# A change to a kernel

A Trainium2 kernel in raw Bass. Each change is traced through the code before it is run; then its result is given, and at the end why.

## The inputs

From the reference program:

~~~python
D_MODEL = 1024
BATCH = 1
SEQ = 128
DEPTH = 2
DEC_BATCH = 1
DEC_SEQ = 512
PAST_LEN = 128
GRID_W = 64
BLOCK = 128
A_HEADS = 8
A_KV_HEADS = 2
A_HEAD_DIM = 64
WINDOW = 128
B_HEADS = 4
B_DK = 128
B_DV = 128
CHUNK = 64
SHORT_CONV = 3
C_HEADS = 8
C_Q_LORA = 384
C_KV_LORA = 256
C_NOPE = 128
C_ROPE = 64
C_V = 128
D_FF = 2816
FFN_CONV = 3
ROPE_BASE = 10000.0
EPS = 1e-6
N_MOD = 6
A_Q = A_HEADS * A_HEAD_DIM
A_KV = A_KV_HEADS * A_HEAD_DIM
B_QK = B_HEADS * B_DK
B_VW = B_HEADS * B_DV
B_CONV_CH = 2 * B_QK + B_VW
EVEN_IN = A_Q + 2 * A_KV + B_CONV_CH + B_VW + 4 * B_HEADS
EVEN_OUT = A_Q + B_VW
ODD_IN = C_Q_LORA + C_KV_LORA + C_ROPE
kernel_name = "hybrid_diffusion_prefix_trunk_step"
~~~

The reference program's inputs, by name, type and shape:

~~~text
x_prompt: float32 [1, 128, 1024]
x_sample: float32 [1, 512, 1024]
cache_attn_k: float32 [1, 1, 128, 2, 64]
cache_attn_v: float32 [1, 1, 128, 2, 64]
state_delta_fwd: float32 [1, 1, 4, 128, 128]
state_delta_bwd: float32 [1, 1, 4, 128, 128]
cache_mla_ckv: float32 [1, 1, 128, 256]
cache_mla_kpe: float32 [1, 1, 128, 64]
c: float32 [1, 1024]
c_ctx: float32 [1024]
w_mod: float32 [2, 1024, 6144]
b_mod: float32 [2, 6144]
norm_pre: float32 [2, 2, 1024]
norm_post: float32 [2, 2, 1024]
ffn_w_up: float32 [2, 1024, 5632]
ffn_conv: float32 [2, 3, 5632]
ffn_w_down: float32 [2, 2816, 1024]
ev_w_in: float32 [1, 1024, 2832]
ev_conv: float32 [1, 3, 1536]
ev_a_log: float32 [1, 2, 4]
ev_dt_bias: float32 [1, 2, 4]
ev_sink: float32 [1, 8]
ev_out_norm: float32 [1, 128]
ev_w_out: float32 [1, 1024, 1024]
od_w_in: float32 [1, 1024, 704]
od_q_norm: float32 [1, 384]
od_kv_norm: float32 [1, 256]
od_w_q_up: float32 [1, 384, 1536]
od_w_kv_up: float32 [1, 256, 2048]
od_w_out: float32 [1, 1024, 1024]
~~~

## The kernel

This version passes the check below. Parts that the changes do not touch are left out, as marked.

~~~python
from contextlib import ExitStack
import numpy as np
import concourse.bass as bass
from concourse import mybir
ALU = mybir.AluOpType
ACT = mybir.ActivationFunctionType
AX_X = mybir.AxisListType.X
F32 = mybir.dt.float32
F32R = mybir.dt.float32r
P = 128
D = 1024
KD = D // P
PROMPT, SAMPLE, PAST = 128, 512, 128
P0, S0 = 1, 130
TW = 644
# ... lines 16 to 18 left out
NT = len(TILES)
# ... lines 20 to 25 left out
FCH = D_FF // P
FH = FCH // 2
# ... lines 28 to 32 left out
V_FCONV, V_BMOD = 128, 392
(C_ID, C_ONES, C_SWAP, C_TRIU, C_TRIL) = range(5)
C_AMASK, C_COS, C_SIN = 5, 9, 13
C_PAIR = 17
C_LEVEL = 18
N_CONST = C_LEVEL + 2 * LEVELS
# ... lines 39 to 76 left out
def build(nc, a, outs):
# ... lines 78 to 87 left out
    def S(name):
        if name not in sems:
            sems[name] = stack.enter_context(nc.semaphore(name))
        return sems[name]
# ... lines 92 to 96 left out
        before = NORMS[:[name for name, _, _ in NORMS].index(tag)]
# ... lines 98 to 123 left out
    def region(n):
        o = at[0]
        at[0] += al(n)
        return o
    def place(name, shape, off, dt=F32):
        return nc.alloc_sbuf_tensor_at(name, [P] + shape, dt, offset=BASE + 4 * off)
    R_X = region(KD * TW)
    R_H = region(2 * KD * TW)
    R_G = region(2 * al(FH * TW))
    R_F = region(KD * TW)
    R_RAW = region(2 * KMAX * P)
    R_W = region(4 * KMAX * P)
    R_CONST = region(17 * P)
    R_DC = region((N_CONST - 17) * P)
    R_VC = region(512)
# ... lines 139 to 145 stand in the diff
    Hh = place("h_hi", [KD, TW], R_H, F32R)
    Hl = place("h_lo", [KD, TW], R_H + KD * TW, F32R)
    Gh = place("g_hi", [FH, TW], R_G, F32R)
    Gl = place("g_lo", [FH, TW], R_G + al(FH * TW), F32R)
    F = place("f_t", [KD, TW], R_F)
# ... lines 151 to 153 left out
    CT = place("consts", [N_CONST, P], R_CONST)
    VC = place("vec_cols", [512], R_VC)
    MOD = [place(f"mod{l}", [96], R_MOD + 96 * l) for l in range(2)]
# ... lines 157 to 159 left out
    def tslot(name, i, shape=None):
        return place(name, shape or [TW], R_T + i * al(TW))
    SQ = [tslot("sq0", 0), tslot("sq1", 1)]
    ACC = tslot("sq_sum", 2)
    RST = tslot("rstd", 3)
    TN = [tslot("scaled0", 4), tslot("scaled1", 5), tslot("scaled2", 2)]
    U = [tslot("u0", 0), tslot("u1", 1)]
# ... lines 167 to 178 stand in the diff
    QKV = place("qkv_b", [12, TW], R_G + 6 * TW)
    SG = place("silu_gate", [4, TW], R_G + 18 * TW)
    AB = tslot("ab_rows", 4)
    KTOK = place("k_tok", [NT, 4, P], R_F)
    VTOK = place("v_tok", [NT, 4, P], R_F + NT * 4 * P)
    gate_at = [R_T + 5 * al(TW)]
    def gate(name, n):
        o = gate_at[0]
        gate_at[0] += al(n)
        assert gate_at[0] <= R_T + 6 * al(TW)
# ... lines 189 to 201 left out
    def hslot(name, i, dt=F32):
        return place(name, [4, P], R_H + 512 * i, dt)
# ... lines 204 to 211 left out
    UU = [hslot(f"u_tok{c}", 9 * c + 5) for c in range(2)]
    RS = [hslot(f"r_inv{c}", 9 * c + 6) for c in range(2)]
    WT = [hslot(f"w_t{c}", 9 * c + 6) for c in range(2)]
# ... lines 215 to 227 stand in the diff
    ASM = place("attn_small", [256], R_T + 3072)
    OA = [place(f"o_attn{s}", [512], R_F + 512 * s) for s in range(2)]
    KW = PAST + TW
# ... lines 231 to 236 left out
    g = [R_G]
# ... lines 238 to 260 left out
    PS = stack.enter_context(nc.psum_tensor("ps", [P, 8 * 512], F32))
    def bank(b, n=512, p=P):
        return PS[0:p, b * 512:b * 512 + n]
# ... lines 264 to 305 left out
    def compact(b, s, h=None):
        ap = bank(b, 256) if h is None else PS[:, b * 512 + 64 * h:b * 512 + 64 * h + 64]
# ... lines 308 to 313 stand in the diff
        return m[:, j, :] if isinstance(j, int) else m[:, bass.ds(j, 1), :].rearrange("p o c -> p (o c)")
    def vcol(base, j):
        return VC[:, base + j:base + j + 1] if isinstance(j, int) else VC[:, bass.ds(j + base, 1)]
# ... lines 317 to 324 left out
        c0, c1 = att_local(t)
# ... lines 326 to 331 left out
    def odd_out_hi(act, u):
        h, t = ODDU[u]
        act.wait_ge(S("c_pv"), u + 1)
        act.activation(Hh[:, h, TILES[t]:TILES[t] + P], COUT, ACT.Copy).then_inc(S("c_out_hi"), 1)
    with stack:
        block = stack.enter_context(nc.Block())
        @block.sync
        def _(sp):
            def raw_free(n):
                if not isinstance(n, int) or n >= 2:
                    sp.wait_ge(w_lo, n - 1)
            def load(n, src, slot=None, k=None):
# ... lines 344 to 346 left out
                sp.dma_start(RAW[slot][:, 0:k, 0:src.shape[-1]], src).then_inc(w_landed[slot], 16)
            def load_two(n, srcs):
                raw_free(n)
                for r in range(2):
                    sp.dma_start(RAW[n % 2][:, 0:BL[n][1], 64 * r:64 * r + 64], srcs[r]).then_inc(w_landed[n % 2], 16)
            def rows(dst, r0, src):
                sp.dma_start(dst[r0:r0 + src.shape[0], :], src).then_inc(S("vec_landed"), 16)
            consts = a["consts"].rearrange("p (c n) -> p c n", n=P)
            sp.dma_start(CT[:, 0:C_LEVEL, :], consts[:, 0:C_LEVEL, :]).then_inc(S("consts_landed"), 16)
# ... lines 356 to 358 left out
            rows(VR[0], V_POST, a["norm_post"].rearrange("l i (k p) -> (l i k) p", p=P))
            rows(VR[0], V_ECONV, a["ev_conv"].rearrange("j t (k p) -> (j t k) p", p=P))
            rows(VR[0], V_QN, a["od_q_norm"].rearrange("j (k p) -> (j k) p", p=P))
            rows(VR[0], V_KVN, a["od_kv_norm"].rearrange("j (k p) -> (j k) p", p=P))
            rows(VR[0], V_ON, a["ev_out_norm"])
            fc = a["ffn_conv"].rearrange("l t (m p) -> (l t m) p", p=P)
            rows(VR[1], 0, fc[0:128, :])
            rows(VR[2], 0, fc[128:256, :])
            rows(VR[3], 0, fc[256:264, :])
            rows(VR[3], 8, a["b_mod"].rearrange("l (m p) -> (l m) p", p=P))
            for t in range(NT):
# ... lines 370 to 380 stand in the diff
                load(c, ein_v[:, :, c * P:(c + 1) * P])
            load(22, ein_v[:, :, 22 * P:22 * P + 16])
            sp.dma_start(CT[:, C_LEVEL:, :], consts[:, C_LEVEL:, :]).then_inc(S("consts_landed"), 16)
            for m in range(2):
                load(N0_EVEN_OUT + m, eout_v[:, :, m * P:(m + 1) * P])
            sp.wait_ge(proj_done, N0_EVEN_IN + 23)
            for c, name in enumerate(("state_delta_fwd", "state_delta_bwd")):
                sp.dma_start(ST[c][:, :, :], a[name][0, 0].rearrange("h k v -> k h v")).then_inc(S("side_landed"), 16)
            sp.wait_ge(S("l2_done"), 8)
            for dst, name in ((DTB, "ev_dt_bias"), (EAL, "ev_a_log")):
                src = a[name][0].rearrange("(o d) h -> o (d h)", o=1).broadcast_to([P, 8])
                sp.dma_start(dst[:, :], src).then_inc(S("side_landed"), 16)
            for c, dst in enumerate((new_fwd, new_bwd)):
                sp.wait_ge(*both("state_done", c, NT))
                sp.dma_start(dst[0, 0].rearrange("h k v -> k h v"), ST[c][:, :, :]).then_inc(S("out_written"), 16)
            for c in range(2):
                sp.wait_ge(*both("o_done", c, NT))
            sp.dma_start(AKC[:, :], a["cache_attn_k"][0, 0].rearrange("t g d -> t (g d)")).then_inc(S("side_landed"), 16)
            sp.dma_start(AV[:, NT, :], a["cache_attn_v"][0, 0].rearrange("t g d -> t (g d)")).then_inc(S("side_landed"), 16)
            sp.dma_start(SNK[:, :], a["ev_sink"].broadcast_to([P, 8])).then_inc(S("side_landed"), 16)
            sp.wait_ge(S("k_out_rows"), 1)
            sp.dma_start(new_k[0, 0].rearrange("t g d -> t (g d)"), AKO[:, :]).then_inc(S("out_written"), 16)
            sp.wait_ge(S("v_rows"), 1)
            sp.dma_start(new_v[0, 0].rearrange("t g d -> t (g d)"), AV[:, 0, :]).then_inc(S("out_written"), 16)
# ... lines 405 to 414 stand in the diff
                for half in range(2):
                    n0, j0 = N0_FFN[l] + half * (2 * FH + KD), half * FH
                    with sp.Fori(0, FH) as j:
# ... lines 418 to 421 left out
                    with sp.Fori(0, KD // 2) as i:
# ... lines 423 to 428 left out
            for k in (KD - 1, POOL_X[-1]):
                sp.wait_ge(*x_ready("post01", k))
            sp.dma_start(CROW[:, :, :], a["cache_mla_ckv"][0, 0].rearrange("t (k c) -> t k c", c=P)).then_inc(S("side_landed"), 16)
            for r in range(2):
                sp.dma_start(KROW[:, 64 * r:64 * r + 64], a["cache_mla_kpe"][0, 0]).then_inc(S("side_landed"), 16)
# ... lines 434 to 436 left out
            for h in range(C_HEADS):
# ... lines 438 to 445 left out
                if h == 0:
                    sp.wait_ge(S("c_out_rows"), 2)
                    sp.dma_start(new_ckv[0, 0].rearrange("t (k c) -> t k c", c=P), CROW[:, :, :]).then_inc(S("out_written"), 16)
                    sp.dma_start(new_kpe[0, 0], KROW[:, 0:64]).then_inc(S("out_written"), 16)
# ... lines 450 to 452 left out
            for t in range(NT):
                sp.wait_ge(S("y_rows_a"), t + 1)
                sp.wait_ge(S("y_rows_v"), t + 1)
                dst = y_prompt[0] if t == 0 else y_sample[0, (t - 1) * P:t * P, :]
                sp.dma_start(dst, XR[t][:, :]).then_inc(S("out_written"), 16)
            sp.wait_ge(S("out_written"), 16 * (2 + 2 + 2 + NT))
        @block.gpsimd
        def _(pool):
            def lo(n, slot=None, k=None):
# ... lines 462 to 464 left out
                pool.tensor_tensor(WL[slot][:, 0:k, :], RAW[slot][:, 0:k, :], WH[slot][:, 0:k, :].bitcast(F32),
                                   ALU.subtract).then_inc(w_lo, 1)
# ... lines 467 to 473 left out
            def post_norm(tag):
                pool.wait_ge(*of("rstd", tag, 1))
                for n, k in enumerate(POOL_X):
# ... lines 477 to 479 left out
                    pool.tensor_tensor(TN[2][:, :], F[:, k, :], RST[:, :], ALU.mult).then_inc(S("norm_delta_p"), 1)
                    pool.wait_ge(*of("delta_p", tag, n + 1))
                    pool.tensor_tensor(X[:, k, :], X[:, k, :], TN[2][:, :], ALU.add).then_inc(S("norm_x_p"), 1)
            def pre_norm(tag):
                for k in range(1, KD, 2):
                    for q, c0, c1 in CONDS:
                        pool.wait_ge(*of("hh", tag, 2 * k + q + 1))
# ... lines 487 to 493 stand in the diff
            pre_norm("pre00")
            for n in range(N0_EVEN_IN, N0_EVEN_IN + 23):
                lo(n + 2)
                if n == 2:
                    pool.wait_ge(S("x_turned"), 2 * NT)
                    pool.memset(QKV[:, :, 0:1], 0.0)
                    pool.memset(QKV[:, :, TW - 1:TW], 0.0).then_inc(S("gpsimd_filled"), 1)
# ... lines 501 to 503 left out
            for r in range(NT):
                def level(lv):
                    for c in range(2):
# ... lines 507 to 518 left out
                        pool.tensor_tensor(BS[c][lv % 2][:, :, :], DA[c][:, :, :], mask, ALU.mult).then_inc(S("level_ready"), 1)
                level(0)
                level(1)
                for c in range(2):
                    mask = CT[:, (C_TRIU, C_TRIL)[c]:(C_TRIU, C_TRIL)[c] + 1, :].broadcast_to([P, 4, P])
                    pool.tensor_tensor(DQ[c][:, :, :], DQ[c][:, :, :], mask, ALU.mult).then_inc(S("decay_masked"), 1)
# ... lines 525 to 528 left out
                for c in range(2):
                    t = tile_of(r, c)
                    pool.tensor_tensor(KL[c][:, :, :], KTOK[:, t, :, :], per_head(EK, 8 * t + 4 * c), ALU.mult
# ... lines 532 to 534 left out
                for c in range(2):
                    t = tile_of(r, c)
                    pool.wait_ge(*both("z_done", c, LEVELS * r + LEVELS - 1))
                    pool.tensor_tensor(KBE[c][:, :, :], KTOK[:, t, :, :], per_head(EB, 8 * t + 4 * c), ALU.mult
                                       ).then_inc(S("kb_ready"), 1)
# ... lines 540 to 549 stand in the diff
                pool.wait_ge(proj_done, N0_FFN[l])
                zero_gaps(S("gpsimd_filled"), *H2)
                for x in (Gh, Gl):
                    x = x[:, :, :].bitcast(F32)
                    pool.memset(x[:, :, 0:1], 0.0)
                    last = pool.memset(x[:, :, TW - 1:TW], 0.0)
# ... lines 556 to 558 left out
                for half in range(2):
                    n0 = N0_FFN[l] + half * (2 * FH + KD)
                    c0 = FH * (2 * l + half)
                    def body(j, ks):
# ... lines 563 to 565 left out
                        pool.tensor_tensor(row(Gl, j)[:, 1:643], GP[:, 1:643], row(Gh, j)[:, 1:643].bitcast(F32),
                                           ALU.subtract).then_inc(S("g_lo_written"), 1)
# ... lines 568 to 585 left out
        def _(act):
            def hi(n, slot=None, k=None, landed=None):
# ... lines 588 to 592 left out
                act.activation(WH[slot][:, 0:k, :], RAW[slot][:, 0:k, :], ACT.Copy).then_inc(w_hi, 1)
            def squares(tag, src, ready, count):
                for k in range(count):
# ... lines 596 to 598 left out
                    act.activation(SQ[k % 2][:, 0:TW], src(k), ACT.Square).then_inc(S("norm_sq"), 1)
# ... lines 600 to 607 left out
            def pre_norm(tag, l, i, ready, between=None):
                for k in range(KD):
                    ready(k)
                    if k >= 2:
                        act.wait_ge(*of("part", tag, k - 1))
# ... lines 613 to 615 left out
                act.wait_ge(*of("part", tag, KD))
                inverse_root(tag, D)
                for k in range(KD):
                    for q, c0, c1 in CONDS:
                        act.wait_ge(*of("scaled", tag, 2 * k + q + 1))
                        col = 2 * (3 * i * 8 + k) + q
                        if k % 2:
                            act.activation(TN[k % 3][:, c0:c1], TN[k % 3][:, c0:c1], ACT.Identity,
                                           bias=MOD[l][:, col:col + 1]).then_inc(S("norm_shifted"), 1)
                        else:
                            act.activation(Hh[:, k, c0:c1], TN[k % 3][:, c0:c1], ACT.Identity,
                                           bias=MOD[l][:, col:col + 1]).then_inc(S("norm_hh"), 1)
                    if k % 2:
                        for q, c0, c1 in CONDS:
                            act.wait_ge(*of("shifted", tag, k + q))
                            act.activation(Hh[:, k, c0:c1], TN[k % 3][:, c0:c1], ACT.Copy).then_inc(S("norm_hh"), 1)
            def f_chunk(tag, l, i, m, b, evac):
# ... lines 633 to 639 left out
                for q, c0, c1 in CONDS:
                    gain = PG[l][i][:, 2 * m + q:2 * m + q + 1] if isinstance(m, int) else PG[l][i][:, bass.ds(2 * m + q, 1)]
                    last = act.activation(row(F, m)[:, c0:c1], row(F, m)[:, c0:c1], ACT.Copy, scale=gain)
                last.then_inc(S("norm_fs"), 1)
# ... lines 644 to 652 stand in the diff
                               ACT.Copy).then_inc(S("x_evac_a"), 1)
            act.wait_ge(S("mod_ready"), 1)
            act.wait_ge(S("x_evac_a"), NT)
# ... lines 656 to 661 left out
            for n in range(23):
# ... lines 663 to 666 left out
                if n < 6:
                    act.activation(halves(QA[:, n, :]), pair(b), ACT.Copy).then_inc(evac_a, 1)
                elif n < 18:
# ... lines 670 to 672 left out
                    act.activation(halves(U[c % 2][:, :]), pair(b), ACT.Copy).then_inc(S("e_u"), 1)
                    act.activation(halves(Y[c % 2][:, :]), pair(b), ACT.Copy,
                                   scale=VC[:, V_ECONV + 12 + c:V_ECONV + 13 + c]).then_inc(evac_a, 1)
# ... lines 676 to 680 left out
                elif n == 22:
                    act.activation(halves(AB[0:16, :]), pair(b, p=16), ACT.Copy).then_inc(evac_a, 1)
# ... lines 683 to 718 left out
            for r in range(NT):
                for c in range(2):
# ... lines 721 to 724 left out
                    act.activation(QG[c][:, :, :], q4(bank(4 * c + 2)), ACT.Exp).then_inc(S("eg"), 1)
                    act.wait_ge(*both("d_abs", c, r + 1))
                    act.activation(DQ[c][:, :, :], DQ[c][:, :, :], ACT.Exp, scale=-1.0).then_inc(S("d_exp"), 1)
                for lv in range(1, LEVELS):
                    for c in range(2):
                        act.wait_ge(*both("z_done", c, LEVELS * r + lv + 1))
                        act.activation(ZS[c][:, :, :], q4(bank(4 * c)), ACT.Copy).then_inc(S("z_written"), 1)
# ... lines 732 to 737 left out
                if r < NT - 1:
                    for c in range(2):
                        act.wait_ge(*both("uw_done", c, r + 1))
                        act.activation(UU[c][:, :, :], q4(bank(4 * c + 2)), ACT.Copy).then_inc(S("u_written"), 1)
# ... lines 742 to 750 left out
            for h in range(4):
# ... lines 752 to 761 left out
                act.activation(Hh[:, 4 + h, :], OD[:, h, :], ACT.Copy).then_inc(S("on_hi"), 1)
            for t in range(NT):
                act.wait_ge(S("va_turned"), t + 1)
                act.activation(AV[:, t, :], bank(6 + t % 2, P), ACT.Copy).then_inc(S("v_rows"), 1)
            def att_out(i, sem):
# ... lines 767 to 784 stand in the diff
                act.activation(PR[s][:, c0:c1], SM[s][:, c0:c1], ACT.Exp, bias=ASM[:, 64 + u:65 + u],
                               scale=A_HD ** -0.5, accum_out=ASM[:, 128 + u:129 + u]).then_inc(S("a_exp"), 1)
# ... lines 787 to 802 left out
            def ffn(l):
                for half in range(2):
                    n0 = N0_FFN[l] + half * (2 * FH + KD)
                    c0 = FH * (2 * l + half)
                    v0 = V_FCONV + (3 * l + 1) * 2 * FCH + half * FH
                    def body(j, ks):
                        c = c0 + j
                        for b in range(2):
# ... lines 811 to 818 left out
                            act.activation(halves(U[b][:, :]), pair(2 * slot), ACT.Copy).then_inc(S("f_u"), 1)
# ... lines 820 to 824 left out
                        act.activation(row(Gh, j)[:, 1:643], GP[:, 1:643], ACT.Copy).then_inc(S("g_hi_written"), 1)
# ... lines 826 to 917 left out
            for t in range(NT):
                act.wait_ge(S("y_turned"), 2 * t + 1)
                act.activation(XR[t][:, 0:512], bank(6), ACT.Copy).then_inc(S("y_rows_a"), 1)
        @block.vector
        def _(dve):
            steps = {}
            def step(ins, signal="dve_step"):
                steps[signal] = steps.get(signal, 0) + 1
                ins.then_inc(S(signal), 1)
                dve.wait_ge(S(signal), steps[signal])
            def sums(tag, count):
                for k in range(count):
# ... lines 930 to 932 left out
                    else:
                        dve.wait_ge(*of("sum", tag, k))
                        dve.tensor_tensor(ACC[:, :], ACC[:, :], SQ[k % 2][:, :], ALU.add).then_inc(S("norm_sum"), 1)
            def pre_norm(tag, l, i):
# ... lines 937 to 944 left out
                for k in range(KD):
                    if k >= 3:
                        dve.wait_ge(*h_ready(tag, k - 3))
                    for q, c0, c1 in CONDS:
                        dve.scalar_tensor_tensor(TN[k % 3][:, c0:c1], X[:, k, c0:c1], PA[l][i][:, 2 * k + q:2 * k + q + 1],
                                                 RST[:, c0:c1], ALU.mult, ALU.mult).then_inc(S("norm_scaled"), 1)
                    if k % 2 == 1:
                        lo(k - 1)
            def post_norm(tag):
                dve.wait_ge(*of("rstd", tag, 1))
                mine = [k for k in range(KD) if k not in POOL_X]
                for n in range(len(mine) + 1):
                    if n < len(mine):
# ... lines 958 to 960 left out
                        dve.tensor_tensor(TN[n % 2][:, :], F[:, mine[n], :], RST[:, :], ALU.mult).then_inc(S("norm_delta_v"), 1)
                    if n >= 1:
# ... lines 963 to 973 stand in the diff
                v0 = vec + (2 * l + i) * 8
                step(dve.scalar_tensor_tensor(
                    dst[l][i][:, :].rearrange("p (k q) -> p k q", q=2),
                    MOD[l][:, m0:m0 + 16].rearrange("p (k q) -> p k q", q=2), 1.0,
                    VC[:, v0:v0 + 8].unsqueeze(2).broadcast_to([P, 8, 2]), op, ALU.mult), signal)
            dve.memset(X[:, :, 0:1], 0.0)
            dve.memset(X[:, :, P0 + PROMPT:S0], 0.0)
            dve.memset(X[:, :, S0 + SAMPLE:TW], 0.0)
            dve.wait_ge(S("vec_turned"), 4)
            dve.tensor_copy(VC[:, 0:122], bank(4, 122)).then_inc(S("vec_cols"), 1)
            dve.tensor_copy(VC[:, 128:488], PS[:, 4 * 512 + 128:4 * 512 + 488]).then_inc(S("vec_cols"), 1)
# ... lines 985 to 1005 stand in the diff
                y, u = Y[c % 2], U[c % 2]
                dve.wait_ge(S("e_u"), c + 1)
                dve.wait_ge(*evacuated(6 + c))
                dve.scalar_tensor_tensor(y[:, 1:643], u[:, 0:642], VC[:, V_ECONV + c:V_ECONV + c + 1], y[:, 1:643],
                                         ALU.mult, ALU.add).then_inc(S("e_conv"), 1)
                dve.wait_ge(S("e_conv"), 2 * c + 1)
                dve.scalar_tensor_tensor(y[:, 1:643], u[:, 2:644], VC[:, V_ECONV + 24 + c:V_ECONV + 25 + c], y[:, 1:643],
                                         ALU.mult, ALU.add).then_inc(S("e_conv"), 1)
            for c in range(8):
                dve.wait_ge(*of("rstd", "l2", c + 1))
                dve.scalar_tensor_tensor(QKV[:, c, 1:643], QKV[:, c, 1:643], P ** -0.5 if c < 4 else 1.0,
                                         [ACC, RST][c % 2][:, 1:643], ALU.mult, ALU.mult).then_inc(S("l2_done"), 1)
# ... lines 1018 to 1032 left out
            for t in range(NT):
                dve.wait_ge(S("kv_turned"), 2 * t + 2)
                dve.tensor_copy(VTOK[:, t, :, :], q4(bank(5 + 2 * (t % 2)))).then_inc(S("v_tok"), 1)
# ... lines 1036 to 1043 left out
            for r in range(NT):
                n0, t0 = LEVELS * r, (LEVELS - 1) * r
                for c in range(2):
# ... lines 1047 to 1050 left out
                    dve.tensor_tensor(DQ[c][:, :, :], q4(bank(4 * c + 2)), per_head(GC, g0), ALU.subtract).then_inc(S("d_args"), 1)
# ... lines 1052 to 1125 left out
            for h in range(4):
                RL = [ACC, RST][h % 2]
                dve.wait_ge(*of("rstd", "on", h + 1))
                dve.scalar_tensor_tensor(OD[:, h, :], OD[:, h, :], VC[:, V_ON:V_ON + 1], RL[:, :],
                                         ALU.mult, ALU.mult).then_inc(S("on_gated"), 1)
                dve.wait_ge(S("on_gated"), 2 * h + 1)
                dve.tensor_tensor(OD[:, h, :], OD[:, h, :], SG[:, h, :], ALU.mult).then_inc(S("on_gated"), 1)
# ... lines 1133 to 1136 left out
            dve.tensor_tensor(Hl[:, 7, :], OD[:, 3, :], Hh[:, 7, :].bitcast(F32), ALU.subtract).then_inc(S("on_lo"), 1)
# ... lines 1138 to 1143 left out
            dve.tensor_copy(AKO[:, :], PS[:, 5 * 512 + P:5 * 512 + 2 * P]).then_inc(S("k_out_rows"), 1)
# ... lines 1145 to 1155 left out
            def att_scale(u):
# ... lines 1157 to 1159 left out
                step(dve.tensor_tensor(ASM[:, u:u + 1], ASM[:, 128 + u:129 + u], ASM[:, 192 + u:193 + u], ALU.add))
                step(dve.reciprocal(ASM[:, u:u + 1], ASM[:, u:u + 1]))
# ... lines 1162 to 1165 left out
                dve.tensor_scalar(OA[i % 2][:, 64 * h:64 * h + 64], PS[:, q0:q0 + 64], ASM[:, u:u + 1], None, ALU.mult
                                  ).then_inc(S("oa_scaled"), 1)
            def att_lo(i):
                t = ATT[i]
# ... lines 1170 to 1185 stand in the diff
                dve.wait_ge(S("a_scores"), u + 1)
                if u >= 2:
                    dve.wait_ge(S("a_exp"), u - 1)
                dve.tensor_tensor_reduce(SM[s][:, c0:c1], PS[:, 512 * s + c0:512 * s + c1],
                                         CT[:, C_AMASK:C_AMASK + 4, :].rearrange("p a b -> p (a b)")[:, c0:c1],
                                         1.0, SNK8[:, h:h + 1], ALU.add, ALU.max, ASM[:, u:u + 1]).then_inc(S("a_rowmax"), 1)
                dve.wait_ge(S("a_rowmax"), u + 1)
# ... lines 1193 to 1211 stand in the diff
                        gains(l, i, 1)
                    gains(l, i, 2)
            def add_square(tag, m, b):
# ... lines 1215 to 1218 left out
                dve.tensor_tensor(ACC[:, :], ACC[:, :], SQ[b][:, :], ALU.add).then_inc(S("norm_sum"), 1)
            def out_evac(n0, tag):
                step(dve.memset(ACC[:, :], 0.0))
# ... lines 1222 to 1225 left out
            def ffn(l):
                for half in range(2):
                    n0 = N0_FFN[l] + half * (2 * FH + KD)
                    c0 = FH * (2 * l + half)
                    v0 = V_FCONV + 3 * l * 2 * FCH + half * FH
                    def body(j):
                        c = c0 + j
                        for b in range(2):
                            dve.wait_ge(evac_a, before(n0, False) + b + 1 + 2 * j)
                            y, u = Y[b], U[b]
                            dve.scalar_tensor_tensor(y[:, 1:643], u[:, 0:642], vcol(v0 + b * FCH, j), y[:, 1:643],
                                                     ALU.mult, ALU.add).then_inc(S(f"f_conv{b}"), 1)
# ... lines 1238 to 1245 left out
                        dve.tensor_tensor(GP[:, 1:643], SILU_A[:, 1:643], Y[1][:, 1:643], ALU.mult).then_inc(S("f_gated"), 1)
# ... lines 1247 to 1331 left out
        def _(pe):
# ... lines 1333 to 1384 left out
            def down_pair(n, g0):
# ... lines 1386 to 1392 left out
                pe.wait_ge(S("g_lo_written"), g0 + FH)
                for b in range(2):
# ... lines 1395 to 1408 stand in the diff
            for b, n in enumerate((122, 128, 128, 104)):
                turn(PS[:, 4 * 512 + 128 * b:4 * 512 + 128 * b + n], VR[b][0:n, :], n).then_inc(S("vec_turned"), 1)
            pe.wait_ge(S("x_landed"), 16 * NT)
            for t in range(NT):
                for part, sem in ((0, "x_evac_a"), (1, "x_evac_v")):
                    if t:
                        pe.wait_ge(S(sem), t)
                    for k in range(4):
                        last = turn(PS[:, (6 + part) * 512 + P * k:(6 + part) * 512 + P * k + P],
# ... lines 1418 to 1428 stand in the diff
            pe.wait_ge(*filled("h_gaps_e"))
            first_pair(0, "pre00")
# ... lines 1431 to 1439 left out
            for t in range(NT):
                turn(PS[:, 6 * 512 + 16 * t:6 * 512 + 16 * t + 16], AB[0:16, TILES[t]:TILES[t] + P], 16).then_inc(S("ab_turned"), 1)
# ... lines 1442 to 1454 left out
            pe.matmul(PS[:, 40:80], ONES, G[:, :], start=True, stop=True).then_inc(S("decay_cols"), 1)
# ... lines 1456 to 1547 left out
            for t in range(NT):
                if t >= 2:
                    pe.wait_ge(S("v_rows"), t - 1)
                turn(hb(6 + t % 2, 0), QA[:, 5, TILES[t]:TILES[t] + P]).then_inc(S("va_turned"), 1)
            pe.wait_ge(S("side_landed"), 16 * 7)
            turn(hb(5, 0), AKC[:, :])
            turn(hb(5, 1), QA[:, 4, P0:P0 + P]).then_inc(S("ka_turned"), 1)
            for c in range(5):
                if c == 4:
                    pe.wait_ge(S("a_roped"), 1)
                pe.matmul(bank(c % 4), const(C_SWAP), QA[:, c, S0:S0 + SAMPLE], start=True, stop=True).then_inc(S("a_swapped"), 1)
# ... lines 1559 to 1578 left out
            def att_values(u):
# ... lines 1580 to 1584 left out
                out = PS[:, (4 + u % 2) * 512 + 64 * h:(4 + u % 2) * 512 + 64 * h + 64]
                tiles = att_tiles(t)
                for x, (c, kt_tile) in enumerate(tiles):
                    last = pe.matmul(out, PT[u % 2][:, c:c + P], AV[:, kt_tile, 64 * (h // 4):64 * (h // 4) + 64],
                                     start=(x == 0), stop=(x == len(tiles) - 1))
                last.then_inc(S("a_pv"), 1)
            def att_out(i):
# ... lines 1592 to 1625 stand in the diff
            pe.wait_ge(S("on_lo"), 1)
            pe.wait_ge(*filled("o_attn_gaps"))
            for m in range(8):
# ... lines 1629 to 1654 left out
            turn(hb(6, 2), KROW[:, :]).then_inc(S("c_ctx_turned"), 1)
# ... lines 1656 to 1662 left out
            pe.matmul(bank(7), const(C_SWAP), KPT[:, PAST + S0:PAST + S0 + SAMPLE], start=True, stop=True).then_inc(S("k_swapped"), 1)
# ... lines 1664 to 1667 left out
            turn(hb(6, 2), KPT[:, PAST + P0:PAST + P0 + P]).then_inc(S("c_out_turned"), 1)
# ... lines 1669 to 1769 left out
def kernel(**inputs):
# ... lines 1771 to 1775 left out
    ins = {name: nc.dram_tensor(f"in_{name}", v.shape, mybir.dt.from_np(v.dtype), kind="ExternalInput").ap()
# ... lines 1777 to 1781 left out
~~~

## The check

Each version is built for the chip and then run in the instruction-level simulator with its race detector on. The run must end, and the outputs must be finite and agree with the reference within bounds. A version can fail by a data race, a semaphore race, a deadlock, NaN or inf, wrong values, a read of memory that it has not written, or a refusal by the build. The simulator fills memory that was never written with NaN and refuses most reads of bytes that still belong to an earlier tile.

## Change 1, to the kernel above

~~~diff
--- before.py
+++ after.py
@@ -139,7 +139,7 @@
     R_MOD = region(2 * 96 + 4 * 16 + 4 * 16)
     R_EPS = region(8)
     R_SC = region(48)
-    R_SCS = region(KD * 4 + P - 4)
+    R_SCS = region(KD * 32)
     R_T = region(6 * al(TW))
     assert BASE + 4 * at[0] <= nc.sbuf_usable_end, (BASE + 4 * at[0], nc.sbuf_usable_end)
     X = place("x_t", [KD, TW], R_X)
@@ -167,12 +167,11 @@
     Y = [tslot("conv0", 2), tslot("conv1", 3)]
     SILU_A = tslot("silu_a", 4)
     GP = tslot("gated", 5)
-    MWS = [place("w_shift", [KD, D], R_H), place("w_scale", [KD, D], R_G + NT * D)]
+    MWS = [place(f"w_mod_first{k}", [2 * D], (R_H if k < 4 else R_G + NT * D) + 2 * D * (k % 4)) for k in range(KD)]
     XR = [place(f"x_rows{t}", [D], R_G + D * t) for t in range(NT)]
-    MROW0 = place("mod_first_rows", [2 * D], R_T + 1024)
+    MROW0 = place("mod_first_rows", [512], R_T + 1024)
     VR = [place(f"vec_rows{b}", [P], R_T + P * b) for b in range(4)]
-    SCX = place("silu_c", [16], R_SC)
-    SCS = place("silu_c_split", [KD * 4 + P - 4], R_SCS, F32R)
+    SCX = place("silu_c", [KD, 32], R_SCS)
     SCE = place("silu_e", [16], R_SC + 16)
     SCR = place("silu_r", [16], R_SC + 32)
     QA = place("qa_ka_va", [6, TW], R_G)
@@ -215,13 +214,11 @@
     KL = [hslot(f"k_state{c}", 9 * c + 8) for c in range(2)]
     ST = [hslot(f"state{c}", 18 + c) for c in range(2)]
     OD = place("o_delta", [4, TW], R_G + 14 * TW)
-    def mod_slot(name, s, dt=F32):
-        return place(name, [KD, 2 * P], R_G + 6 * TW + s * 2 * KD * P, dt)
-    MW = [mod_slot(f"w_mod_raw{s}", s) for s in range(3)]
-    ML = [mod_slot(f"w_mod_lo{s}", s, F32R) for s in range(3)]
-    MH = [mod_slot(f"w_mod_hi{s}", 3 + s, F32R) for s in range(2)]
-    MPARTS, MK = 40, 5
-    MROW = [place(f"mod_rows{s}", [2 * P], R_T + 3328 + 2 * P * s) for s in range(2)]
+    MSLOTS = 5
+    MW = [place(f"w_mod_raw{s}", [2 * D], R_G + 6 * TW + s * 2 * D) for s in range(MSLOTS)]
+    MROUNDS = 5
+    MPARTS = KD * MROUNDS
+    MROW = place("mod_rows", [512], R_T + 3328)
     SM = [place(f"scores{s}", [512], R_T + 512 * s) for s in range(2)]
     PR = [place(f"probs{s}", [512], R_T + 1024 + 512 * s) for s in range(2)]
     PT = [place(f"probs_t{s}", [512], R_T + 2048 + 512 * s) for s in range(2)]
@@ -308,6 +305,8 @@
         return ap.rearrange("p (b s) -> p b s", s=s)
     def per_head(m, g0):
         return m[:, g0:g0 + 4].unsqueeze(2).broadcast_to([P, 4, P])
+    def mod_columns_of(i):
+        return (i + 1) // 3, 2 * D * ((i + 1) % 3)
     ALLU = [(t, h) for t in ATT for h in range(A_HEADS)]
     ODDU = [(h, t) for h in range(C_HEADS) for t in ATT]
     def row(m, j):
@@ -370,11 +369,8 @@
                 src = a["x_prompt"][0] if t == 0 else a["x_sample"][0, (t - 1) * P:t * P, :]
                 sp.dma_start(XR[t][:, :], src).then_inc(S("x_landed"), 16)
             wm = [a["w_mod"][l].rearrange("(k p) m -> p k m", p=P) for l in range(2)]
-            for part in range(2):
-                for q in range(2):
-                    m0 = part * D + q * D // 2
-                    sp.dma_start(MWS[part][:, :, q * D // 2:(q + 1) * D // 2], wm[0][:, :, m0:m0 + D // 2]
-                                 ).then_inc(S(f"mod_first_landed{2 * part + q}"), 16)
+            for k in range(KD):
+                sp.dma_start(MWS[k][:, :], wm[0][:, k, 0:2 * D]).then_inc(S(f"mod_first_landed{k}"), 16)
             for c in range(4):
                 load_two(c, [ein_v[:, :, 64 * h:64 * h + 64] for h in (c, c + 4)])
             for c in range(4, 22):
@@ -405,10 +401,10 @@
             for u in range(MPARTS):
                 if u == 2:
                     sp.wait_ge(S("on_lo"), 1)
-                if u >= 3:
-                    sp.wait_ge(S("mod_rows_done"), 4 + u - 2)
-                l, m0 = (0, 2 * D + 2 * P * u) if u < 16 else (1, 2 * P * (u - 16))
-                sp.dma_start(MW[u % 3][:, :, :], wm[l][:, :, m0:m0 + 2 * P]).then_inc(S(f"mod_landed{u % 3}"), 16)
+                if u >= MSLOTS:
+                    sp.wait_ge(S("mod_done"), KD + u - MSLOTS + 1)
+                l, m0 = mod_columns_of(u // KD)
+                sp.dma_start(MW[u % MSLOTS][:, :], wm[l][:, u % KD, m0:m0 + 2 * D]).then_inc(S(f"mod_landed{u % MSLOTS}"), 16)
             for m in range(2, 8):
                 load(N0_EVEN_OUT + m, eout_v[:, :, m * P:(m + 1) * P])
             def ffn_loads(l):
@@ -487,7 +483,7 @@
                         pool.tensor_tensor(Hl[:, k, c0:c1], TN[k % 3][:, c0:c1], Hh[:, k, c0:c1].bitcast(F32),
                                            ALU.subtract).then_inc(S("norm_hl_p"), 1)
             pool.memset(EPSC[:, :], EPS).then_inc(S("gpsimd_filled"), 1)
-            pool.wait_ge(S("mod_rows_done"), 4)
+            pool.wait_ge(S("mod_done"), 4)
             zero_gaps(S("gpsimd_filled"), *H2)
             lo(0)
             lo(1)
@@ -540,10 +536,6 @@
             for c in range(2):
                 pool.wait_ge(*both("o_done", c, NT))
             zero_gaps(S("gpsimd_filled"), *(x[:, 0:4, :] for x in H2))
-            for u in range(MPARTS):
-                pool.wait_ge(S("mod_hi"), u + 1)
-                pool.tensor_tensor(ML[u % 3][:, 0:MK, :], MW[u % 3][:, 0:MK, :], MH[u % 2][:, 0:MK, :].bitcast(F32),
-                                   ALU.subtract).then_inc(S("mod_lo_p"), 1)
             for n in range(N0_EVEN_OUT, N0_EVEN_OUT + 8):
                 lo(n + 2)
             def ffn(l):
@@ -644,9 +636,6 @@
             act.preload_act_table_set("natural_log_exp_and_others")
             act.wait_ge(S("vec_cols"), 2)
             act.activation(SCE[:, :], VC[:, 0:16], ACT.Exp, scale=-1.0).then_inc(S("exp_c"), 1)
-            act.wait_ge(S("silu_c"), 2)
-            sc4 = SCS[:, 0:KD * 4].rearrange("p (k f) -> p k f", f=4)
-            act.activation(sc4[:, :, 0:2], SCX[:, :].rearrange("p (q k) -> p k q", q=2), ACT.Copy).then_inc(S("silu_hi"), 1)
             for t in range(NT):
                 act.wait_ge(S("x_turned"), 2 * t + 1)
                 act.activation(X[:, 0:4, TILES[t]:TILES[t] + P], bank(6).rearrange("p (k c) -> p k c", c=P),
@@ -767,18 +756,10 @@
                 t = ATT[i]
                 act.wait_ge(S("oa_turned"), i + 1)
                 act.activation(Hh[:, 0:4, TILES[t]:TILES[t] + P], q4(bank(6)), ACT.Copy).then_inc(S(sem), 1)
-            def mod_hi(u):
-                act.wait_ge(S(f"mod_landed{u % 3}"), 16 * (u // 3 + 1))
-                if u >= 2:
-                    act.wait_ge(S("mod_rows_done"), 4 + u - 1)
-                act.activation(MH[u % 2][:, :, :], MW[u % 3][:, :, :], ACT.Copy).then_inc(S("mod_hi"), 1)
             act.wait_ge(S("on_lo"), 1)
-            mod_hi(0)
             for u, (t, h) in enumerate(ALLU):
                 s = u % 2
                 c0, c1 = att_local(t)
-                if u + 1 < MPARTS:
-                    mod_hi(u + 1)
                 act.wait_ge(S("a_max"), u + 1)
                 if u >= 2:
                     act.wait_ge(S("a_turned"), u - 1)
@@ -963,11 +944,12 @@
                         k = mine[n - 1]
                         dve.wait_ge(*of("delta_v", tag, n))
                         dve.tensor_tensor(X[:, k, :], X[:, k, :], TN[(n - 1) % 2][:, :], ALU.add).then_inc(S("norm_x_v"), 1)
-            def mod_columns(l, m0, m1, b, c0):
-                step(dve.tensor_tensor(MOD[l][:, 2 * m0:2 * m1].rearrange("p (m q) -> p m q", q=2),
-                                       PS[:, b * 512 + c0:b * 512 + c0 + 2 * (m1 - m0)].rearrange("p (m q) -> p m q", q=2),
-                                       VC[:, V_BMOD + 48 * l + m0:V_BMOD + 48 * l + m1].unsqueeze(2).broadcast_to([P, m1 - m0, 2]),
-                                       ALU.add))
+            def mod_columns(l, m0, b, signal):
+                v0 = V_BMOD + 48 * l + m0
+                step(dve.tensor_tensor(MOD[l][:, 2 * m0:2 * m0 + 32].rearrange("p (j t q) -> p j t q", t=4, q=2),
+                                       bank(b).rearrange("p (t j r) -> p j t r", t=4, r=32)[:, :, :, 0:2],
+                                       VC[:, v0:v0 + 16].rearrange("p (j t) -> p j t", t=4).unsqueeze(3).broadcast_to([P, 4, 4, 2]),
+                                       ALU.add), signal)
             def gains(l, i, part, signal="dve_step"):
                 dst, vec, op = ((PA, V_PRE, ALU.add), (PG, V_POST, ALU.mult))[part - 1]
                 m0 = 2 * 8 * (3 * i + part)
@@ -985,21 +967,17 @@
             dve.wait_ge(S("exp_c"), 1)
             step(dve.tensor_scalar(SCR[:, :], SCE[:, :], 1.0, None, ALU.add))
             step(dve.reciprocal(SCR[:, :], SCR[:, :]))
-            step(dve.tensor_tensor(SCX[:, :], SCR[:, :], VC[:, 0:16], ALU.mult), "silu_c")
-            dve.memset(SCS[:, :].bitcast(F32), 0.0).then_inc(S("silu_c"), 1)
+            step(dve.memset(SCX[:, :, :], 0.0))
+            dve.tensor_tensor(SCX[:, :, 0:2], SCR[:, :].rearrange("p (q k) -> p k q", q=2),
+                              VC[:, 0:16].rearrange("p (q k) -> p k q", q=2), ALU.mult).then_inc(S("silu_c"), 1)
             for t in range(NT):
                 dve.wait_ge(S("x_turned"), 2 * t + 2)
                 dve.tensor_copy(X[:, 4:8, TILES[t]:TILES[t] + P], q4(bank(7))).then_inc(S("x_evac_v"), 1)
             dve.wait_ge(*filled("eps"))
-            dve.wait_ge(S("silu_hi"), 1)
-            sc4 = SCS[:, 0:KD * 4].rearrange("p (k f) -> p k f", f=4)
-            dve.tensor_tensor(sc4[:, :, 2:4], SCX[:, :].rearrange("p (q k) -> p k q", q=2), sc4[:, :, 0:2].bitcast(F32),
-                              ALU.subtract).then_inc(S("silu_lo"), 1)
-            for q in range(4):
-                dve.wait_ge(S("mod_rows_done"), q + 1)
-                dve.tensor_copy(MROW0[0:2, 512 * q:512 * q + 512], bank(q, p=2)).then_inc(S("mod_rows"), 1)
-            dve.wait_ge(S("mod_turned"), 4)
-            mod_columns(0, 0, 16, 5, 0)
+            dve.wait_ge(S("mod_done"), KD)
+            dve.tensor_copy(MROW0[:, :], bank(0)).then_inc(S("mod_rows"), 1)
+            dve.wait_ge(S("mod_turned"), 1)
+            mod_columns(0, 0, 5, "mod_cols")
             gains(0, 0, 1, "mod_ready")
             pre_norm("pre00", 0, 0)
             for c in range(12):
@@ -1170,16 +1148,13 @@
                 dve.wait_ge(S("oa_hi"), i + 1)
                 dve.tensor_tensor(Hl[:, 0:4, TILES[t]:TILES[t] + P], q4(bank(6)),
                                   Hh[:, 0:4, TILES[t]:TILES[t] + P].bitcast(F32), ALU.subtract).then_inc(S("oa_lo"), 1)
-            def mod_rows(u):
-                dve.wait_ge(S("mod_rows_done"), 4 + u + 1)
-                if u >= 2:
-                    dve.wait_ge(S("mod_turned"), 4 + u - 1)
-                dve.tensor_copy(MROW[u % 2][0:4, :], bank(7, 256, 4)).then_inc(S("mod_rows"), 1)
-            def mod_lo(u):
-                dve.wait_ge(S("mod_hi"), u + 1)
-                dve.tensor_tensor(ML[u % 3][:, MK:, :], MW[u % 3][:, MK:, :], MH[u % 2][:, MK:, :].bitcast(F32),
-                                  ALU.subtract).then_inc(S("mod_lo_v"), 1)
-            mod_lo(0)
+            def mod_rows(i):
+                dve.wait_ge(S("mod_done"), KD * (i + 2))
+                dve.tensor_copy(MROW[:, :], bank(7)).then_inc(S("mod_rows"), 1)
+            def mod_out(i):
+                dve.wait_ge(S("mod_turned"), i + 2)
+                l, m0 = mod_columns_of(i)
+                mod_columns(l, m0 // P, 6, "mod_cols")
             for u, (t, h) in enumerate(ALLU):
                 s = u % 2
                 c0, c1 = att_local(t)
@@ -1193,19 +1168,17 @@
                 dve.tensor_scalar(ASM[:, 64 + u:65 + u], ASM[:, u:u + 1], -A_HD ** -0.5, None, ALU.mult).then_inc(S("a_max"), 1)
                 if u >= 2:
                     att_scale(u - 2)
-                if u >= 1:
-                    mod_rows(u - 1)
+                if u % KD == 0 and u:
+                    mod_rows(u // KD - 1)
+                if u % KD == 1 and u > 1:
+                    mod_out(u // KD - 1)
                 if h == 4 and t != ATT[0]:
                     att_lo(ATT.index(t) - 1)
-                if u + 1 < MPARTS:
-                    mod_lo(u + 1)
-            mod_rows(39)
+            mod_rows(MROUNDS - 1)
             att_scale(len(ALLU) - 2)
             att_scale(len(ALLU) - 1)
+            mod_out(MROUNDS - 1)
             att_lo(NT - 1)
-            dve.wait_ge(S("mod_turned"), 4 + 40)
-            mod_columns(0, 16, 48, 7, 352)
-            mod_columns(1, 0, 48, 7, 352 + 64)
             for l in range(2):
                 for i in range(2):
                     if (l, i) != (0, 0):
@@ -1395,14 +1368,15 @@
                     pair_chunk(n, b, FH - 1, (Gh, Gl), FH)
             def turn(out, src, rows=P):
                 return pe.transpose(out, src, IDENT[0:rows, 0:rows])
-            def mod_part(w, c0, n, b):
-                for k in range(KD):
-                    last = pe.matmul(bank(b, n, 2), SCX[:, k:16:8], w[:, k, c0:c0 + n], start=(k == 0), stop=(k == KD - 1))
-                last.then_inc(S("mod_rows_done"), 1)
-            def mod_turn(q, rows, n, b, c0):
-                pe.wait_ge(S("mod_rows"), q + 1)
-                for j in range(n):
-                    last = turn(PS[:, b * 512 + c0 + 2 * j:b * 512 + c0 + 2 * j + 2], rows[0:2, P * j:P * j + P], 2)
+            def mod_part(w, k, b):
+                for j in range(4):
+                    last = pe.matmul(PS[32 * j:32 * j + 32, b * 512:b * 512 + 512], SCX[:, k, :], w[:, 512 * j:512 * j + 512],
+                                     start=(k == 0), stop=(k == KD - 1))
+                last.then_inc(S("mod_done"), 1)
+            def mod_turn(n, rows, b):
+                pe.wait_ge(S("mod_rows"), n)
+                for j in range(4):
+                    last = turn(PS[:, b * 512 + P * j:b * 512 + P * j + P], rows[:, P * j:P * j + P])
                 last.then_inc(S("mod_turned"), 1)
             pe.wait_ge(S("consts_landed"), 16)
             pe.wait_ge(S("vec_landed"), 16 * 12)
@@ -1418,11 +1392,10 @@
                                     XR[t][:, (4 * part + k) * P:(4 * part + k + 1) * P])
                     last.then_inc(S("x_turned"), 1)
             pe.wait_ge(S("silu_c"), 1)
-            for q in range(4):
-                pe.wait_ge(S(f"mod_first_landed{q}"), 16)
-                mod_part(MWS[q // 2], 512 * (q % 2), 512, q)
-            for q in range(4):
-                mod_turn(q, MROW0[:, 512 * q:512 * q + 512], 4, 5, 8 * q)
+            for k in range(KD):
+                pe.wait_ge(S(f"mod_first_landed{k}"), 16)
+                mod_part(MWS[k], k, 0)
+            mod_turn(1, MROW0, 5)
             H = (Hh, Hl)
             pe.wait_ge(S("mod_ready"), 1)
             pre_stat("pre00")
@@ -1592,34 +1565,26 @@
                 pe.wait_ge(S("oa_scaled"), 8 * (i + 1))
                 if i:
                     pe.wait_ge(S("oa_lo"), i)
+                pe.wait_ge(S("mod_cols"), i + 2)
                 for k in range(4):
                     last = turn(hb(6, k), OA[i % 2][:, P * k:P * k + P])
                 last.then_inc(S("oa_turned"), 1)
             for u in range(len(ALLU) + 2):
                 if u < len(ALLU):
                     att_scores(u)
+                if u % KD == 0 and u:
+                    if u > KD:
+                        pe.wait_ge(S("oa_lo"), u // KD - 1)
+                    mod_turn(u // KD + 1, MROW, 6)
+                if u < MPARTS:
+                    pe.wait_ge(S(f"mod_landed{u % MSLOTS}"), 16 * (u // MSLOTS + 1))
+                    mod_part(MW[u % MSLOTS], u % KD, 7)
                 if 1 <= u <= len(ALLU):
                     att_turn(u - 1)
                 if u >= 2:
                     att_values(u - 2)
                 if u % 8 == 3 and u > 8:
                     att_out(u // 8 - 1)
-                if 1 <= u <= MPARTS:
-                    pe.wait_ge(S("mod_rows"), 4 + u)
-                    for j in range(2):
-                        c = 7 * 512 + 352 + 4 * (u - 1) + 2 * j
-                        last = pe.matmul(PS[:, c:c + 2], MROW[(u - 1) % 2][0:4, P * j:P * j + P], CT[0:4, C_PAIR, 0:2],
-                                         start=True, stop=True)
-                    last.then_inc(S("mod_turned"), 1)
-                if u < MPARTS:
-                    pe.wait_ge(S("mod_lo_p"), u + 1)
-                    pe.wait_ge(S("mod_lo_v"), u + 1)
-                    pe.wait_ge(S("silu_lo"), 1)
-                    for k in range(KD):
-                        for x, w in enumerate((MH[u % 2], ML[u % 3])):
-                            last = pe.matmul(bank(7, 2 * P), SCS[:, 4 * k:4 * k + P], w[:, k, :], start=(k == 0 and x == 0),
-                                             stop=(k == KD - 1 and x == 1))
-                    last.then_inc(S("mod_rows_done"), 1)
             att_out(NT - 1)
             pe.wait_ge(S("oa_hi"), NT)
             pe.wait_ge(S("oa_lo"), NT)
~~~

### Trace

1. Hunks in order.
- R_SCS grows from 156 to 256 words.
- MWS becomes eight [2*D] tiles in R_H and R_G. MROW0 becomes [512] and SCX becomes [KD,32] in R_SCS. SCS goes.
- MW becomes five [2*D] slots. ML and MH go, MPARTS = 40, and there is one MROW [512].
- `mod_columns_of` is new.
- sync: eight first loads on `mod_first_landed{k}`; 40 loads on `mod_landed{u % 5}`, freed by `mod_done`.
- gpsimd: waits `mod_done` 4; its ML loop is gone.
- scalar: `silu_hi` and `mod_hi` are gone.
- vector: `mod_columns` is rewritten; SCX is memset and filled; `mod_rows(i)` and `mod_out(i)` replace the per-part work.
- tensor: `mod_part` writes four column tiles of bank 0 or 7; `mod_turn` writes bank 5 or 6; the attention loop is reordered.

2. Placement. MWS tiles 0 to 3 take 4*2048 = 8192 words of R_H, which has 2*8*644 = 10304. Tiles 4 to 7 run from R_G+5120 to R_G+13312, and 2*al(7084) is at least 14168. MW ends at 6*644 + 5*2048 = 14104, also inside. MROW ends at 3840, under 6*644 = 3864. The region growth is 96 words. This closes.

3. SCX. `step(dve.memset(SCX[:, :, :], 0.0))` waits for itself, then columns 0:2 are written and raise `silu_c` to 1, which the tensor queue awaits. All 32 columns are written before the matmul reads them. The old wait for `silu_c` 2 has left with the scalar block.

4. `mod_part`: stationary SCX[:, k, :] is [128,32], moving [128,512], and the output is partitions 32j..32j+31 of one bank. That fits one bank. The Trainium skill's PSUM page scopes `first_mm` to bank × quadrant and lets different column tiles share a bank, so the four groups do not clear each other. The four j write all 128 partitions, so `bank(0)` and `bank(7)` copies read only written words.

5. First modulation. Does anyone overwrite MWS early? The gap fill on gpsimd waits `mod_done` 4, exactly k = 0..3, the tiles in R_H. Vector copies bank 0 at `mod_done` 8, tensor turns it at `mod_rows` 1, and vector reads bank 5 at `mod_turned` 1. The tensor queue awaits `mod_ready` before anything else there. This closes.

6. Layout in `mod_columns`. Row 32j+q of MROW0, column 128t+p, holds column 512j+128t+p of the modulation, chunk 4j+t. Turning piece t puts it at bank column 128t + 32j + q, on partition p. The read is `"p (t j r) -> p j t r"`, axes (j, t, q). The output is `"p (j t q) -> p j t q"`, axes (j, t, q), and the bias is (j, t) too. At axes (a, b) the output chunk is 4a+b, and the input is j=a, t=b, chunk 4a+b. At a=0, b=1, output chunk 1 receives chunk 1; at a=0, b=2, output chunk 2 receives chunk 2. Shapes are 4,4,2 on both sides. Nothing stops here.

7. Sync ring. For u = 5 the wait is `mod_done` 8+5-5+1 = 9, the completion of part 0. For u = 39 it is 8+35 = 43, the completion of part 34, slot 4. The landed wait for u = 39 is 16*8. Only tensor raises `mod_done`. This closes.

8. Attention loop, first trips. At u = 0..7 tensor runs `att_scores(u)`, `mod_part(..., u, 7)`, then `att_turn(u-1)` and `att_values(u-2)`. After u = 7, `mod_done` is 16 and `att_values(5)` is issued. Vector meanwhile scales unit u-2 at trip u, so `att_scale(5)` falls at its trip 7, with its producer at tensor trip 7. No obstacle yet.

9. Trip u = 8, tensor. The order is `att_scores(8)`; then `if u % KD == 0 and u:` with `u > KD` false, so `mod_turn(2, MROW, 6)`, whose first line is `pe.wait_ge(S("mod_rows"), n)` with n = 2; then `mod_part`, `att_turn(7)`, and last `att_values(6)`. The count of `mod_rows` is 1, from MROW0. Who raises it to 2?

10. Trip u = 8, vector. After the row maximum comes `att_scale(u - 2)`, that is `att_scale(6)`, and only after it `mod_rows(u // KD - 1)`, that is `mod_rows(0)`, which raises `mod_rows` to 2. `att_scale(6)` reads `PS[:, q0:q0 + 64]` into OA, the product that `att_values(6)` writes and signals with `a_pv`. The wait inside `att_scale` is among lines left out, but the scale consumes unit 6's product, so a correct one has to await `a_pv` 7. The only visible increment of `a_pv` is `last.then_inc(S("a_pv"), 1)`, once per `att_values`; the seventh is `att_values(6)`.

11. The ring: tensor at `mod_turn(2)` awaits `mod_rows` 2; that needs vector past `att_scale(6)`; that needs `a_pv` 7; that stands behind `mod_turn(2)` on the tensor queue. Could the matmuls of `att_values(6)` pass the wait? Matmuls stay in program order by the Trainium skill's TensorE page, and a wait on the queue holds what follows. In the old loop the `mod_rows` wait stood after `att_values(u-2)`, so it had no such ring. The new tail places `mod_rows(MROUNDS - 1)` before `att_scale(38)`, which suits tensor trip 40; the loop body has the opposite order.

12. Remaining places. Bank 7 is refilled at u = 8 only after `mod_rows` 2. MROW is rewritten only after `mod_out` of the previous round. Bank 6: `att_out` waits `mod_cols` i+2 and `mod_turn` waits `oa_lo`. These orders hold. One loss: tensor no longer awaits scalar's `mod_hi` before bank 7 at u = 0, so the order against `AV` copies from bank 7 (t = 3) rests on waits among the left-out lines; nothing printed decides it.

13. Weighing. The ring at u = 8 stands on every schedule and ends the run before all outputs exist. The bank 7 question is merely possible. The forecast is that the run stops in the even-layer attention at the first `mod_turn` of the loop.

Verdict before the run: it deadlocks (chance of passing: 2 in 100).

### Result

The version deadlocked.

~~~text
DeadlockException: Deadlock detected!
simulate(): machine quiescent with 43 timeline(s) still parked — deadlock:
  core 0 I-1008: parked on SemWait { wait: SyncWait { sync_type: semaphore, id: 100, ant_name: Some("w_hi_written"), wait_mode: sem_ge_imm, wait_value: Some(26), wait_reg: None }, receive_overhead_ns: 35 }
  core 0 I-2140: parked on SemWait { wait: SyncWait { sync_type: semaphore, id: 190, ant_name: Some("a_turned"), wait_mode: sem_ge_imm, wait_value: Some(8), wait_reg: None }, receive_overhead_ns: 4 }
  core 0 I-327: parked on SemWait { wait: SyncWait { sync_type: semaphore, id: 131, ant_name: Some("mod_done"), wait_mode: sem_ge_imm, wait_value: Some(17), wait_reg: None }, receive_overhead_ns: 0 }
[cut]
~~~

## Trying a fix

Steps 10 and 11 found it: sync parks on `mod_done` 17, raised by part 8, behind `mod_turn(2)`; the `a_turned` 8 wait needs `att_turn(7)`, also behind. `mod_rows` must precede `att_scale`. Step 12's order behind the `AV` copies gets a wait for `v_rows` NT too.

~~~diff
--- before.py
+++ after.py
@@ -1167,8 +1167,8 @@
                 dve.wait_ge(S("a_rowmax"), u + 1)
                 dve.tensor_scalar(ASM[:, 64 + u:65 + u], ASM[:, u:u + 1], -A_HD ** -0.5, None, ALU.mult).then_inc(S("a_max"), 1)
+                if u % KD == 0 and u:
+                    mod_rows(u // KD - 1)
                 if u >= 2:
                     att_scale(u - 2)
-                if u % KD == 0 and u:
-                    mod_rows(u // KD - 1)
                 if u % KD == 1 and u > 1:
                     mod_out(u // KD - 1)
@@ -1570,4 +1570,5 @@
                     last = turn(hb(6, k), OA[i % 2][:, P * k:P * k + P])
                 last.then_inc(S("oa_turned"), 1)
+            pe.wait_ge(S("v_rows"), NT)
             for u in range(len(ALLU) + 2):
                 if u < len(ALLU):
~~~

At trip 8 vector needs only `a_scores` 9 and `mod_done` 16 before `mod_rows` reaches 2, and both stand before `mod_turn(2)` on the tensor queue; trips 16 to 32 and the tail repeat this. The wait for `v_rows` NT adds no ring, since its copies await only turns already issued. The view in `mod_columns` is left alone. Chance of passing: 66 in 100.

The patched version passed the check.

The passed run confirms that the ring is gone, but tests neither hunk alone; the patched version was not run on a chip. The swap cures. The `v_rows` wait may not be needed: it guesses at left-out lines. The forecast's "vector needs only `a_scores` 9 and `mod_done` 16" is false: trip 8 also awaits `a_exp` 7 and `a_rowmax` 9.

## Why change 1 failed

The rule comes from the code: each queue runs its printed order, and a wait holds what follows it. A step that raises a count must not stand behind one that needs work queued after the wait for that count.

Before the change, tensor waited for `mod_rows` after `att_values(u - 2)`, so vector's `att_scale(u - 2)` could finish first. By the Trainium skill's TensorE page, matmuls keep program order, so a chip would hang as well; not run.

The trace in hindsight. Steps 9 to 11 decided it. Step 10 inferred `a_pv` 7 from left-out lines; the deadlock and its cure support it.

The patched version leaves `mod_columns` alone and passed the value check. The turned bank holds chunk 4j+t at piece t and column tile j; the view of the bank has the axes (j, t), and so have the output and the bias, so in the printed code the product of chunk 4a+b is added to the bias of chunk 4a+b. The run shows only that the outputs agree with the reference within the bounds. The pass alone does not prove this layout right.

For the doubt in step 12 about bank 7 and the `AV` copies the patched version adds a wait for `v_rows` NT. The numbers in steps 7 and 8 recount correctly.

To carry over. When a change moves a cross-engine handshake inside a software-pipelined loop, write out both queues' order for the first trip that uses it, and check that the step raising the awaited semaphore does not stand behind one that needs work queued after the wait.
